# A change to a kernel

A Trainium2 kernel in raw Bass. Each change is traced through the code before it is run; then its result is given, and at the end why.

## The inputs

From the reference program:

~~~python
D_MODEL = 1024
BATCH = 1
SEQ = 512
DEPTH = 2
DEC_BATCH = 8
DEC_SEQ = 16
PAST_LEN = 1024
CHUNK = 64
Q_BLOCK = 128
N_A_LAYERS = max(1, DEPTH // 2)
N_B_LAYERS = DEPTH - N_A_LAYERS
DH_A = 64
H_A = D_MODEL // (2 * DH_A)
DV_A = 2 * DH_A
H_B = 16
DH_B = D_MODEL // H_B
D_FF = ((8 * D_MODEL + 3 * 256 - 1) // (3 * 256)) * 256
ROPE_THETA = 10000.0
EPS = 1e-6
kernel_name = 'yoco_diffattn_stickbreaking_stream_step'
_drawn_inputs = setup_inputs
def setup_inputs(seed: int = 0) -> dict:
    key = jax.random.key(seed)
    ks = jax.random.split(key, 20)
    def nrm(k, shape, scale=1.0):
        return jax.random.normal(k, shape, jnp.float32) * scale
    qkv_cols = 2 * H_A * 2 * DH_A + H_A * DV_A
    return {
        'x_prompt': nrm(ks[0], (BATCH, SEQ, D_MODEL)),
        'x_sample': nrm(ks[1], (DEC_BATCH, DEC_SEQ, D_MODEL)),
        'cache_k_a': nrm(ks[2], (N_A_LAYERS, DEC_BATCH, PAST_LEN, H_A, 2, DH_A)),
        'cache_v_a': nrm(ks[3], (N_A_LAYERS, DEC_BATCH, PAST_LEN, H_A, DV_A)),
        'cache_k_s': nrm(ks[4], (DEC_BATCH, PAST_LEN, H_B, DH_B)),
        'cache_v_s': nrm(ks[5], (DEC_BATCH, PAST_LEN, H_B, DH_B)),
        'norm_mix_g': 1.0 + nrm(ks[6], (DEPTH, D_MODEL), 0.02),
        'norm_ffn_g': 1.0 + nrm(ks[7], (DEPTH, D_MODEL), 0.02),
        'w_qkv_a': nrm(ks[8], (N_A_LAYERS, D_MODEL, qkv_cols), D_MODEL ** -0.5),
        'q_norm_g_a': 1.0 + nrm(ks[9], (N_A_LAYERS, DH_A), 0.02),
        'k_norm_g_a': 1.0 + nrm(ks[10], (N_A_LAYERS, DH_A), 0.02),
        'lambda_a': nrm(ks[11], (N_A_LAYERS, 4, DH_A), 0.1),
        'subln_g_a': 1.0 + nrm(ks[12], (N_A_LAYERS, DV_A), 0.02),
        'w_o_a': nrm(ks[13], (N_A_LAYERS, H_A * DV_A, D_MODEL), (H_A * DV_A) ** -0.5),
        'kv_norm_g': 1.0 + nrm(ks[14], (D_MODEL,), 0.02),
        'w_kv_s': nrm(ks[15], (D_MODEL, 2 * H_B * DH_B), D_MODEL ** -0.5),
        'w_q_b': nrm(ks[16], (N_B_LAYERS, D_MODEL, H_B * DH_B), D_MODEL ** -0.5),
        'w_o_b': nrm(ks[17], (N_B_LAYERS, H_B * DH_B, D_MODEL), (H_B * DH_B) ** -0.5),
        'w_gate_up': nrm(ks[18], (DEPTH, D_MODEL, 2 * D_FF), D_MODEL ** -0.5),
        'w_down': nrm(ks[19], (DEPTH, D_FF, D_MODEL), D_FF ** -0.5),
    }
def setup_inputs(seed=0):
    import zlib
    import numpy as np
    out = dict(_drawn_inputs(seed))
    spreads = {}
    factors = {'norm_ffn_g': 3.348,
     'q_norm_g_a': 3.154,
     'subln_g_a': 4.008,
     'kv_norm_g': 8.28,
     'cache_k_s': 4.686}
    for name, (base, spread) in spreads.items():
        noise = np.random.default_rng([zlib.crc32(name.encode()), seed]).standard_normal(out[name].shape)
        drawn = base * np.exp(spread * noise) if base else spread * noise
        out[name] = __import__('jax').numpy.asarray(drawn.astype(out[name].dtype))
    for name, factor in factors.items():
        out[name] = (out[name] * factor).astype(out[name].dtype)
    return out
~~~

## The kernel

This version passes the check below. Parts that the changes do not touch are left out, as marked.

~~~python
from contextlib import ExitStack, contextmanager
import numpy as np
import concourse.bass as bass
from concourse import mybir
F32 = mybir.dt.float32
F32R = mybir.dt.float32r
ALU = mybir.AluOpType
ACT = mybir.ActivationFunctionType
AX = mybir.AxisListType
P = 128
D = 1024
KT = D // P
SEQ, DEC_B, DEC_T, PAST = 512, 8, 16, 1024
TOK = SEQ + DEC_B * DEC_T
TT = TOK // P
HALF = TOK // 2
DH = 64
D_FF = ((8 * D + 3 * 256 - 1) // (3 * 256)) * 256
UC = 256
QB = SEQ // P
G = 2
KEYS = PAST + DEC_T
EPS = 1e-6
LAM_INIT = 0.2
SCALE = DH ** -0.5
NEG = -1.0e30
CHUNKS = [8, 8, 6]
# ... lines 28 to 31 left out
G_MIX0, G_FFN0, G_KV, G_MIX1, G_FFN1 = range(5)
class Chain:
    def __init__(self, eng, sem):
        self.eng, self.sem, self.n, self.at = eng, sem, 0, None
    def value(self):
        return self.n if self.at is None else self.at + self.n
    def link(self, ins):
        ins.then_inc(self.sem, 1)
        self.n += 1
        self.eng.wait_ge(self.sem, self.value())
    @contextmanager
    def loop(self, count, steps):
        start = self.n
        with self.eng.Fori(0, count) as i:
            self.at = i * steps if steps else None
            yield i
            assert self.n == start + steps, (self.n - start, steps)
            self.at = None
        self.n = start + count * steps
def program(nc, a_x, a_w, a_ka, a_va, a_ks, a_vs, a_const, a_small, o_y, o_ka, o_va, o_ks, o_vs):
    with ExitStack() as ctx:
        def sem(name):
            return ctx.enter_context(nc.semaphore(name))
        def sb(stack, name, shape, dt=F32):
            return stack.enter_context(nc.sbuf_tensor(name, shape, dt))
        xT = sb(ctx, "xT", [P, KT, TOK])
        work = sb(ctx, "work", [P, KT, TOK])
        qks = sb(ctx, "qks", [P, 2 * KT, P])
# ... lines 60 to 66 left out
        st = sb(ctx, "st", [P, 96])
        rope_c = sb(ctx, "rope_c", [P, 2, TT, DH])
        rope_s = sb(ctx, "rope_s", [P, 2, TT, DH])
        rows = sb(ctx, "rows", [P, 2, TOK])
# ... lines 71 to 80 left out
        with ExitStack() as s:
            qp0 = [sb(s, f"qp0_{x}", [P, 2, SEQ], F32R) for x in ("hi", "lo")]
            kp0 = [sb(s, f"kp0_{x}", [P, SEQ], F32R) for x in ("hi", "lo")]
            vp0 = [sb(s, f"vp0_{x}", [P, QB, P], F32R) for x in ("hi", "lo")]
            wt = [sb(s, f"wt_{x}", [P, 2, 2, QB, P], F32R) for x in ("hi", "lo")]
            pw = sb(s, "pw", [P, 2, 2, SEQ])
# ... lines 87 to 99 stand in the diff
        with ExitStack() as s:
            sb(s, "pad_h", [P, 2 * KT * TOK])
# ... lines 102 to 105 left out
        ps = ctx.enter_context(nc.psum_tensor("ps", [P, 8, 512], F32))
        def sems(prefix, names):
            return {n: sem(f"{prefix}_{n}") for n in names.split()}
# ... lines 109 to 113 left out
        qk = sems("qk", "ev sq ms rstd rot tr tev stored vstored")
# ... lines 115 to 118 left out
        units, u0, m0 = {}, 0, 0
        for name, n, per in order:
            units[name] = (u0, m0, per)
            u0, m0 = u0 + n, m0 + n * per
        UNITS = u0
# ... lines 124 to 134 left out
        def split_lo(dve, ph, j, s):
# ... lines 136 to 139 left out
            nc.vector.tensor_tensor(w_lo[s][:, :, :], w_raw[:, s, :, :], w_hi[s][:, :, :].bitcast(F32),
                                    ALU.subtract).then_inc(lo_done, 1)
        def settle(eng):
            eng.sem_inc(settled, 1)
        def mm3(out, s_hi, s_lo, m_hi, m_lo, first, last):
            nc.tensor.matmul(out, s_hi, m_hi, start=first, stop=False, skip_group_check=True)
# ... lines 146 to 154 stand in the diff
            def act(self, act, x_ready, h_free):
                s = self.s
# ... lines 157 to 165 stand in the diff
                        .then_inc(s["hi"], 1)
# ... lines 167 to 193 stand in the diff
                    last.then_inc(self.s["ms"], 1)
        def token_unit(pe, ph, j, s, ev, ev0, h_ready=None):
            pe.wait_ge(lo_done, j + (units[ph][0] + 1))
# ... lines 197 to 213 left out
        NH = TT * UC // DH
        sumsq, rstd = st[:, 8:8 + NH], st[:, 32:32 + NH]
# ... lines 216 to 243 left out
            nc.vector.tensor_scalar(sumsq, sumsq, 1.0 / DH, EPS, ALU.mult, ALU.add).then_inc(qk["ms"], 1)
# ... lines 245 to 261 left out
        def feature_unit(pe, ph, j, s, m_hi, m_lo, kts, bank0, frees, ready=(), ready_last=()):
# ... lines 263 to 281 left out
        def in_pairs(eng, n, step, chain=None, links=0):
# ... lines 283 to 293 left out
        def residual_pe(pe, ph, j0, x0, m_hi, m_lo, kts, ready=(), ready_last=()):
            def step(j, s):
                first = isinstance(j, int) and j == 0
                frees = [(x_done, j * 2 + (x0 + n - 1)) if not (first and x0 == 0) else None for n in range(2)]
                feature_unit(pe, ph, j + j0, s, m_hi, m_lo, kts, 4, frees,
                             ready if first else (), ready_last if first else ())
# ... lines 300 to 303 left out
            def step(j, s):
                split_lo(dve, ph, j + (j0 + 1), 1 - s)
                for n in range(2):
                    dve.wait_ge(mm, tiles_before(ph, j + j0) + (n + 1))
                    x = xT[:, bass.ds(j * 2 + n, 1), :].rearrange("p a (h c) -> p (a h) c", h=2)
                    nc.vector.tensor_tensor(x, banks(4 + 2 * n), x, ALU.add).then_inc(x_done, 1)
# ... lines 310 to 314 left out
                def step(j, s):
                    first = isinstance(j, int) and j == 0 and f0 == 0
                    frees = [None, None] if first else [(ff["gate"], j + f0), (ff["up"], j + f0)]
                    ready = h_ready if isinstance(j, int) and j == 0 and c == 0 else ()
                    feature_unit(pe, ph, j + j0, s, h_hi, h_lo, KT, 0, frees, ready)
# ... lines 320 to 326 left out
                def step(j, s):
                    split_hi(act, ph, j + (j0 + 1), 1 - s)
                    act.wait_ge(mm, tiles_before(ph, j + j0) + 1)
                    if not (isinstance(j, int) and j + f0 < 2):
                        act.wait_ge(ff["up"], j + (f0 - 1))
                    nc.scalar.activation(sg[:, s, :].rearrange("p (h c) -> p h c", h=2), banks(0),
                                         ACT.Silu).then_inc(ff["gate"], 1)
                    act.wait_ge(ff["up"], j + (f0 + 1))
                    nc.scalar.activation(gu_hi[:, bass.ds(j, 1), :], gu[:, s:s + 1, :], ACT.Copy)\
                        .then_inc(ff["hi"], 1)
# ... lines 337 to 359 left out
        w_flat = [x[1][:, :, :].rearrange("p k c -> p (k c)") for x in (w_hi, w_lo)]
# ... lines 361 to 365 left out
        class Prompt:
            def __init__(self, layer):
                self.b = layer == "B"
                self.s = sems("p" + layer, "zero hi lo s p tr thi tlo pv o" + (" abs ln sub" if self.b else " nm w"))
                self.maps = 2 if self.b else 1
# ... lines 371 to 447 left out
                def step(t, r, i):
                    if nxt := self.ahead(t, r, i, 2):
                        self.pe_s(pe, *nxt)
                    self.pe_t(pe, t, i)
                    if i > 0:
                        self.pe_pv(pe, t, r, i - 1)
                    elif not (isinstance(t, int) and t == 0):
                        self.pe_pv(pe, t - 1, 1 - r, QB - 1)
# ... lines 456 to 530 left out
                    nc.vector.tensor_scalar(m, m, -SCALE, None, ALU.mult).then_inc(s["nm"], 1)
# ... lines 532 to 553 left out
                nc.vector.tensor_tensor(x, z, x, ALU.subtract).then_inc(s["sub"], 1)
# ... lines 555 to 561 left out
            def dve(self, dve, ch):
# ... lines 563 to 567 left out
                            nc.vector.tensor_tensor(lo, src, hi.bitcast(F32), ALU.subtract).then_inc(s["lo"], 1)
# ... lines 569 to 576 left out
                def step(t, r, i):
                    if not (isinstance(t, int) and t == KT - 1) and i in (0, 1):
                        split(t + 1, 1 - r, ((0, 1, 2), (3,))[i])
                    if nxt := self.ahead(t, r, i, 2):
                        scores(dve, ch, *nxt)
                    if not self.b and (nxt := self.ahead(t, r, i, 1)):
# ... lines 583 to 648 stand in the diff
                    last.then_inc(s["s"], 1)
# ... lines 650 to 663 stand in the diff
                            out = ps[0:DEC_T, 5, 0:self.c]
                        if self.b:
                            last = nc.tensor.transpose(out, src, ident)
                        else:
                            last = nc.tensor.matmul(out, src, sel_r[g][:, :], start=True, stop=True,
                                                    skip_group_check=True)
                    last.then_inc(s["wt"], 1)
                def V(b, g):
# ... lines 672 to 688 stand in the diff
                    settle(pe)
                    r = self.r
                    for t in range(KT):
# ... lines 692 to 772 stand in the diff
                    o = ps[:, 5, 256:256 + KT * self.r].rearrange("p (t r) -> p t r", t=KT)
                    dst = work[:, :, bass.ds(b * DEC_T + SEQ, DEC_T)]
                    if self.b:
                        nc.vector.tensor_scalar(dst[0:DH], o[0:DH, :, 0:DEC_T], 1.0, None, ALU.mult)
                        last = nc.vector.tensor_scalar(dst[DH:P], o[DH:P, :, DEC_T:], 1.0, None, ALU.mult)
# ... lines 778 to 784 stand in the diff
            act.wait_ge(*ready)
            def square(m):
                if m >= 2:
                    act.wait_ge(sub["y"], m - 1)
                nc.scalar.activation(sqb[m % 2][:, :, :], work[:, 2 * m:2 * m + 2, :], ACT.Square)\
                    .then_inc(sub["sq"], 1)
            square(0)
            for m in range(KT // 2):
# ... lines 793 to 798 left out
                nc.scalar.activation(h_hi[:, 2 * m:2 * m + 2, :], work[:, 2 * m:2 * m + 2, :], ACT.Copy,
                                     scale=gsub).then_inc(sub["hi"], 1)
# ... lines 801 to 825 left out
        kq = sems("b", "kev vev qev hi lo kstored vstored")
        def kq_pe(pe, ph, ev, ready):
            def step(j, s):
                first = isinstance(j, int) and j == 0
                frees = [None, None] if first else [(ev, j * 2 - 1), (ev, j * 2)]
                feature_unit(pe, ph, j, s, h_hi, h_lo, KT, 0, frees, ready if first else ())
            in_pairs(pe, 4, step)
        def kq_act(act, ph, ev, tile0, scale):
            def step(j, s):
                split_hi(act, ph, j + 1, 1 - s)
                for n in range(2):
# ... lines 837 to 840 left out
                    nc.scalar.activation(qkp[:, t, HALF:SEQ], ps[:, b + 1:b + 2, 0:SEQ - HALF], ACT.Copy,
                                         scale=scale)
# ... lines 843 to 850 stand in the diff
        block = ctx.enter_context(nc.Block())
        @block.sync
        def _(sp_):
            sp_.dma_start(small[:, :], a_small).then_inc(loaded["small"], 16)
            sp_.dma_start(xT[:, :, :], a_x).then_inc(loaded["x"], 16)
            sp_.dma_start(const[:, :], a_const).then_inc(loaded["const"], 16)
            def load(u, s):
                if not isinstance(u, int):
                    sp_.wait_ge(lo_done, u - 1)
# ... lines 860 to 866 stand in the diff
        @block.gpsimd
        def _(pool):
            def store_k(i, j):
                pool.wait_ge(qk["rot"], i + (j + 1))
                settle(pool)
                nc.gpsimd.dma_start(o_ka[:, bass.ds((i + (j - 4)) * UC, UC)].rearrange("(t p) c -> p t c", p=P),
                                    rot).then_inc(qk["stored"], 16)
            with pool.Fori(0, 4) as i:
                store_k(i, 4)
            pool.wait_ge(qk["ev"], 12 * TT)
            nc.gpsimd.dma_start(o_va.rearrange("(t p) c -> p t c", p=P), v5[:, :, :]).then_inc(qk["vstored"], 16)
# ... lines 878 to 884 stand in the diff
            pool.wait_ge(kq["vev"], 4 * TT)
            nc.gpsimd.dma_start(o_vs.rearrange("(t p) c -> p t c", p=P), v5[:, :, :]).then_inc(kq["vstored"], 16)
# ... lines 887 to 893 stand in the diff
            act.wait_ge(loaded["const"], 16)
            nc.scalar.activation(constr[:, :], const[:, 0:C_SEL], ACT.Copy).then_inc(setup["const"], 1)
            act.wait_ge(setup["lam_in"], 1)
            nc.scalar.activation(st[:, 4:6], st[:, 4:6], ACT.Exp).then_inc(setup["lam_exp"], 1)
# ... lines 898 to 924 left out
            norms["mix1"].act(act, (x_done, X_F0), (mm, tiles_before("qb", 0)))
# ... lines 926 to 937 left out
        def _(dve):
# ... lines 939 to 954 left out
            for w in range(2):
# ... lines 956 to 960 left out
                last = nc.vector.tensor_tensor(rope_s[:, w, :, 32:64], sin, g[0], ALU.mult)
# ... lines 962 to 969 left out
                    for s in range(2):
                        qk_dve(dve, ch, i * 2 + (4 * which + 2 + s), s, which)
# ... lines 972 to 978 stand in the diff
            ffn_dve(dve, "ff0", 0)
            norms["kv"].dve(dve)
            in_pairs(dve, 4, lambda j, s: split_lo(dve, "ks", j + 1, 1 - s))
            in_pairs(dve, 4, lambda j, s: split_lo(dve, "vs", j + 1, 1 - s))
# ... lines 983 to 989 stand in the diff
                    .then_inc(kq["lo"], 1)
            residual_dve(dve, "ob", 0)
# ... lines 992 to 994 left out
        def _(pe):
# ... lines 996 to 1002 stand in the diff
                    token_unit(pe, "qkv", i * 2 + k, k % 2, qk["ev"], 0)
# ... lines 1004 to 1010 left out
            pa.pe(pe)
            sa.pe(pe)
# ... lines 1013 to 1032 stand in the diff
    c[:, C_ID:C_ID + P] = np.eye(P)
    c[:, C_MA:C_MA + P] = np.where(r[None, :] // 64 <= r[:, None] // 64, 0.0, NEG)
# ... lines 1035 to 1052 left out
def kernel(x_prompt, x_sample, cache_k_a, cache_v_a, cache_k_s, cache_v_s, norm_mix_g, norm_ffn_g, w_qkv_a,
# ... lines 1054 to 1059 left out
    def ffn_units(layer):
# ... lines 1061 to 1063 left out
        for n in CHUNKS:
            yield units_of(pairs[:, f * UC:(f + n) * UC])
# ... lines 1066 to 1074 stand in the diff
        gains.reshape(5 * KT, P).T, np.asarray(subln_g_a).reshape(P, 1),
        np.broadcast_to(np.concatenate([q_norm_g_a[0], k_norm_g_a[0]]), (P, 2 * DH)),
# ... lines 1077 to 1097 left out
    y, ka, va = split(tokens["y"], D), split(tokens["ka"], 8, 2, DH), split(tokens["va"], 8, P)
    ks, vs = split(tokens["ks"], 16, DH), split(tokens["vs"], 16, DH)
    return (y[0], y[1], ka[0][None], va[0][None], ks[0], vs[0], ka[1][None], va[1][None], ks[1], vs[1])
~~~

## The check

Each version is built for the chip and then run in the instruction-level simulator with its race detector on. The run must end, and the outputs must be finite and agree with the reference within bounds. A version can fail by a data race, a semaphore race, a deadlock, NaN or inf, wrong values, a read of memory that it has not written, or a refusal by the build. The simulator fills memory that was never written with NaN and refuses most reads of bytes that still belong to an earlier tile.

## Change 1, to the kernel above

~~~diff
--- before.py
+++ after.py
@@ -87,13 +87,17 @@
             sb(s, "pad_qkv", [P, 2 * KT * SEQ + TT * D])
             pp = sb(s, "pp", [P, 2, 2, SEQ])
         with ExitStack() as s:
-            kbuf = [sb(s, f"kbuf{g}", [P, 4, PAST]) for g in range(G)]
-            vbuf = [sb(s, f"vbuf{g}", [P, KT, 512]) for g in range(G)]
+            k_raw = sb(s, "k_raw", [P, 2, 4, 512])
+            v_raw = sb(s, "v_raw", [P, 2, 4, 512])
+            v_hi = sb(s, "v_hi", [P, 2, 2, 512], F32R)
+            v_lo = sb(s, "v_lo", [P, 2, 2, 512], F32R)
             sp = [sb(s, f"sp{g}", [P, KEYS]) for g in range(G)]
+            sz = sb(s, "sz", [P, KEYS])
             sw = sb(s, "sw", [P, KEYS])
-            swt = [sb(s, f"swt{g}", [P, KT, P]) for g in range(G)]
+            swt = [[sb(s, f"swt{g}_{x}", [P, KT, P], F32R) for x in ("hi", "lo")] for g in range(G)]
             swn = [sb(s, f"swn{g}", [DEC_T, P]) for g in range(G)]
-            qs = sb(s, "qs", [P, G, 640])
+            qs = [sb(s, f"qs_{x}", [P, G, 640], F32R) for x in ("hi", "lo")]
+            kn = [sb(s, f"kn_{x}", [P, KT, DEC_T], F32R) for x in ("hi", "lo")]
             osb = sb(s, "osb", [32, D])
             vnew = sb(s, "vnew", [DEC_T, G, 512])
             sel_r = [sb(s, f"sel_r{g}", [P, 64]) for g in range(G)]
@@ -146,9 +150,10 @@
             nc.tensor.matmul(out, s_hi, m_lo, start=False, stop=False, skip_group_check=True)
             return nc.tensor.matmul(out, s_lo, m_hi, start=False, stop=last, skip_group_check=True)
         class Norm:
-            def __init__(self, name, gain, again=False):
-                self.gain, self.again = gain, again
-                self.s = sems(name, "hi lo" if again else "sq sum ms mean std rstd y hi lo")
+            s = sems("norm", "sq sum ms mean std rstd y hi lo")
+            def __init__(self, gain, n, full, again=False):
+                self.gain, self.again, self.full, self.n = gain, again, full, n
+                self.ready = (self.s["lo"], (n + 1) * KT)
             def g(self, t):
                 c = S_G + self.gain * KT + t
                 return small[:, c:c + 1]
@@ -157,9 +162,9 @@
                 if not self.again:
                     act.wait_ge(*x_ready)
                     nc.scalar.activation(work[:, :, :], xT[:, :, :], ACT.Square).then_inc(s["sq"], 1)
-                    act.wait_ge(s["mean"], 1)
+                    act.wait_ge(s["mean"], self.full + 1)
                     nc.scalar.activation(rows[:, 1, :], rows[:, 1, :], ACT.Sqrt).then_inc(s["std"], 1)
-                    act.wait_ge(s["y"], 1)
+                    act.wait_ge(s["y"], self.full + 1)
                 act.wait_ge(*h_free)
                 for t in range(KT):
                     nc.scalar.activation(h_hi[:, t, :], work[:, t, :], ACT.Copy, scale=self.g(t))\
@@ -167,27 +172,27 @@
             def dve(self, dve):
                 s = self.s
                 if not self.again:
-                    dve.wait_ge(s["sq"], 1)
+                    dve.wait_ge(s["sq"], self.full + 1)
                     nc.vector.tensor_reduce(rows[:, 0, :], work[:, :, :].rearrange("p k n -> p n k"),
                                             AX.X, ALU.add).then_inc(s["sum"], 1)
-                    dve.wait_ge(s["ms"], 1)
+                    dve.wait_ge(s["ms"], self.full + 1)
                     nc.vector.tensor_scalar(rows[:, 1, :].rearrange("p (h n) -> p h n", h=2),
                                             ps[:, 0:2, 0:HALF], 1.0 / D, EPS, ALU.mult, ALU.add)\
                         .then_inc(s["mean"], 1)
-                    dve.wait_ge(s["std"], 1)
+                    dve.wait_ge(s["std"], self.full + 1)
                     nc.vector.reciprocal(rows[:, 0, :], rows[:, 1, :]).then_inc(s["rstd"], 1)
-                    dve.wait_ge(s["rstd"], 1)
+                    dve.wait_ge(s["rstd"], self.full + 1)
                     nc.vector.tensor_tensor(work[:, :, :], xT[:, :, :],
                                             rows[:, 0, :].unsqueeze(1).broadcast_to([P, KT, TOK]),
                                             ALU.mult).then_inc(s["y"], 1)
                 for t in range(KT):
-                    dve.wait_ge(s["hi"], t + 1)
+                    dve.wait_ge(s["hi"], self.n * KT + (t + 1))
                     nc.vector.scalar_tensor_tensor(h_lo[:, t, :], work[:, t, :], self.g(t),
                                                    h_hi[:, t, :].bitcast(F32), ALU.mult, ALU.subtract)\
                         .then_inc(s["lo"], 1)
             def pe(self, pe):
                 if not self.again:
-                    pe.wait_ge(self.s["sum"], 1)
+                    pe.wait_ge(self.s["sum"], self.full + 1)
                     for h in range(2):
                         last = nc.tensor.matmul(ps[:, h, 0:HALF], ones[:, :],
                                                 rows[:, 0, h * HALF:(h + 1) * HALF], start=True, stop=True)
@@ -583,66 +588,105 @@
                         self.dve_combine(dve, ch, *nxt)
                     self.dve_tlo(dve, t, i)
                 self.walk(dve, start, ch, 16 if self.b else 32, step, lambda: None)
+        k_hl = [x.rearrange("p (s t k) -> p s t k", s=2, t=4) for x in w_flat]
         class Sample:
             def __init__(self, layer, ka, va, vnew_src):
                 self.b = layer == "B"
                 self.ka, self.va, self.vsrc = ka, va, vnew_src
-                self.s = sems("s" + layer, "k0 k1 v0 v1 n0 n1 q s x p wt wev wne pv oev otr o" +
-                              (" ln" if self.b else " nm"))
+                self.s = sems("s" + layer, "zero kr0 kr1 vr0 vr1 n0 n1 qhi q s x p khi klo kused vhi vlo vused "
+                              "wt whi wev wne pv oev otr o" + (" abs ln sub" if self.b else " nm"))
                 self.r = 32 if self.b else DEC_T
                 self.c = P if self.b else 64
-            def schedule(self, eng, chain, links, S, W, V, O):
-                S(0, 0)
-                W(0, 0)
-                loop = chain.loop(DEC_B - 1, links) if chain is not None else eng.Fori(0, DEC_B - 1)
-                with loop as b:
-                    S(b, 1), V(b, 0), W(b, 1)
-                    S(b + 1, 0), V(b, 1), O(b), W(b + 1, 0)
-                b = DEC_B - 1
-                S(b, 1), V(b, 0), W(b, 1), V(b, 1), O(b)
-            def pool(self, pool, k_begin, v_begin):
-                s = self.s
+            def walk(self, eng, chain, links, step, tail):
+                step(0, 0), step(0, 1)
+                loop = chain.loop(DEC_B - 2, links) if chain is not None else eng.Fori(0, DEC_B - 2)
+                with loop as i:
+                    step(i + 1, 0), step(i + 1, 1)
+                step(DEC_B - 1, 0), step(DEC_B - 1, 1)
+                tail()
+            @staticmethod
+            def other(b, g, d):
+                b2, g2 = b + (g + d) // 2, (g + d) % 2
+                return None if isinstance(b2, int) and not 0 <= b2 < DEC_B else (b2, g2)
+            @staticmethod
+            def at_start(b, g=None):
+                return isinstance(b, int) and b == 0 and not g
+            def loads(self, sp_, begin):
+                s = self.s
+                for w in begin:
+                    sp_.wait_ge(*w)
                 def load(b, g):
                     n = b * 2 + g
-                    if not isinstance(b, int):
-                        pool.wait_ge(s["s"], b * 2 + (g - 1))
-                        settle(pool)
-                    nc.gpsimd.dma_start(kbuf[g][:, :, :].rearrange("p t k -> p (t k)"),
-                                        self.ka[bass.ds(n, 1), :, :].rearrange("a p k -> (a p) k"))\
-                        .then_inc(s[f"k{g}"], 16)
-                    if not isinstance(b, int):
-                        pool.wait_ge(s["pv"], b * 2 + (g - 1))
-                        settle(pool)
-                    nc.gpsimd.dma_start(vbuf[g][:, :, :].rearrange("p t k -> p (t k)"),
-                                        self.va[bass.ds(n, 1), :, :].rearrange("a p k -> (a p) k"))\
-                        .then_inc(s[f"v{g}"], 16)
-                    nc.gpsimd.dma_start(vnew[:, g, :], self.vsrc[bass.ds(b * DEC_T + SEQ, DEC_T),
-                                                                 g * 512:(g + 1) * 512])\
-                        .then_inc(s[f"n{g}"], 16)
-                for w in k_begin + v_begin:
+                    for h in range(2):
+                        for raw, src, done, r in ((k_raw, self.ka, s["klo"], s[f"kr{h}"]),
+                                                  (v_raw, self.va, s["vlo"], s[f"vr{h}"])):
+                            if not self.at_start(b, g):
+                                sp_.wait_ge(done, n * 4 + (2 * h - 2))
+                            sp_.dma_start(raw[:, h, :, :].rearrange("p t k -> p (t k)"),
+                                          src[bass.ds(n * 2 + h, 1), :, :].rearrange("a p k -> (a p) k"))\
+                                .then_inc(r, 16)
+                    if not (isinstance(b, int) and b == 0):
+                        sp_.wait_ge(s["pv"], b * 2 + (g - 1))
+                    sp_.dma_start(vnew[:, g, :], self.vsrc[bass.ds(b * DEC_T + SEQ, DEC_T),
+                                                           g * 512:(g + 1) * 512]).then_inc(s[f"n{g}"], 16)
+                load(0, 0), load(0, 1)
+                with sp_.Fori(1, DEC_B) as b:
+                    load(b, 0), load(b, 1)
+            def k_part(self, q):
+                return k_raw[:, q // 2, :, (q % 2) * 256:(q % 2) * 256 + 256]
+            def v_part(self, q):
+                return v_raw[:, q // 2, (q % 2) * 2:(q % 2) * 2 + 2, :]
+            def k_split_hi(self, act, b, g, qs_):
+                s = self.s
+                for q in qs_:
+                    act.wait_ge(s[f"kr{q // 2}"], b * 32 + (g * 16 + 16))
+                    if not (self.at_start(b, g) and q < 2):
+                        act.wait_ge(s["kused"], b * 8 + (g * 4 + q - 1))
+                    nc.scalar.activation(k_hl[0][:, q % 2], self.k_part(q), ACT.Copy).then_inc(s["khi"], 1)
+            def k_split_lo(self, dve, b, g, qs_):
+                s = self.s
+                for q in qs_:
+                    dve.wait_ge(s["khi"], b * 8 + (g * 4 + q + 1))
+                    nc.vector.tensor_tensor(k_hl[1][:, q % 2], self.k_part(q), k_hl[0][:, q % 2].bitcast(F32),
+                                            ALU.subtract).then_inc(s["klo"], 1)
+            def v_split_hi(self, act, b, g, qs_):
+                s = self.s
+                for q in qs_:
+                    act.wait_ge(s[f"vr{q // 2}"], b * 32 + (g * 16 + 16))
+                    if not (self.at_start(b, g) and q < 2):
+                        act.wait_ge(s["vused"], b * 8 + (g * 4 + q - 1))
+                    nc.scalar.activation(v_hi[:, q % 2], self.v_part(q), ACT.Copy).then_inc(s["vhi"], 1)
+            def pool(self, pool, begin):
+                s = self.s
+                for w in begin:
                     pool.wait_ge(*w)
-                load(0, 0)
-                load(0, 1)
-                with pool.Fori(1, DEC_B) as b:
-                    load(b, 0)
-                    load(b, 1)
+                for x in qs:
+                    nc.gpsimd.memset(x[:, :, :].bitcast(F32), 0.0).then_inc(s["zero"], 1)
+                def lo(b, g):
+                    for q in range(4):
+                        pool.wait_ge(s["vhi"], b * 8 + (g * 4 + q + 1))
+                        nc.gpsimd.tensor_tensor(v_lo[:, q % 2], self.v_part(q), v_hi[:, q % 2].bitcast(F32),
+                                                ALU.subtract).then_inc(s["vlo"], 1)
+                with pool.Fori(0, DEC_B) as b:
+                    lo(b, 0), lo(b, 1)
             def pe(self, pe):
                 s = self.s
                 def S(b, g):
                     n = b * 2 + g
-                    pe.wait_ge(s[f"k{g}"], b * 16 + 16)
                     pe.wait_ge(s["q"], b + 1)
-                    if not (isinstance(n, int) and n == 0):
+                    if not self.at_start(b, g):
                         pe.wait_ge(s["x"], n)
-                    for h in range(2):
+                    for q in range(4):
+                        pe.wait_ge(s["klo"], n * 4 + (q + 1))
+                        out = ps[:, q // 2, (q % 2) * 256:(q % 2) * 256 + 256]
                         for t in range(4):
-                            nc.tensor.matmul(ps[:, h, :], qs[:, g, t * P:(t + 1) * P],
-                                             kbuf[g][:, t, h * 512:(h + 1) * 512], start=t == 0, stop=t == 3,
-                                             skip_group_check=True)
+                            last = mm3(out, qs[0][:, g, t * P:(t + 1) * P], qs[1][:, g, t * P:(t + 1) * P],
+                                       k_hl[0][:, q % 2, t, :], k_hl[1][:, q % 2, t, :], t == 0, t == 3)
+                        last.then_inc(s["kused"], 1)
                     for t in range(4):
-                        last = nc.tensor.matmul(ps[:, 2, 0:DEC_T], qs[:, g, t * P:(t + 1) * P],
-                                                qks[:, KT + 4 * g + t, bass.ds(b * DEC_T, DEC_T)],
-                                                start=t == 0, stop=t == 3 and not self.b, skip_group_check=True)
+                        last = mm3(ps[:, 2, 0:DEC_T], qs[0][:, g, t * P:(t + 1) * P],
+                                   qs[1][:, g, t * P:(t + 1) * P], kn[0][:, 4 * g + t, :],
+                                   kn[1][:, 4 * g + t, :], t == 0, t == 3 and not self.b)
                     if self.b:
                         last = nc.tensor.matmul(ps[:, 2, 0:DEC_T], constr[:, 0:P], constr[:, C_MS:C_MS + DEC_T],
                                                 start=False, stop=True, skip_group_check=True)
@@ -650,14 +694,14 @@
                 def W(b, g):
                     n = b * 2 + g
                     pe.wait_ge(s["p"], n + 1)
-                    if not (isinstance(n, int) and n == 0):
+                    if not self.at_start(b, g):
                         pe.wait_ge(s["wev"], n)
                         pe.wait_ge(s["wne"], n)
-                    if not (isinstance(b, int) and b == 0):
-                        pe.wait_ge(s["o"], b) if g == 0 else None
+                    if g == 0 and not self.at_start(b):
+                        pe.wait_ge(s["o"], b)
                     for k in range(KT + 1):
-                        rows = P if k < KT else DEC_T
-                        src = sp[g][:, k * P:k * P + rows]
+                        rows_ = P if k < KT else DEC_T
+                        src = sp[g][:, k * P:k * P + rows_]
                         if k < KT:
                             out = ps[:, 3 + k * self.c // 512, k * self.c % 512:k * self.c % 512 + self.c]
                         else:
@@ -672,17 +716,22 @@
                     n = b * 2 + g
                     pe.wait_ge(s["wev"], n + 1)
                     pe.wait_ge(s["wne"], n + 1)
-                    pe.wait_ge(s[f"v{g}"], b * 16 + 16)
                     pe.wait_ge(s[f"n{g}"], b * 16 + 16)
                     r = self.r
+                    for q in range(4):
+                        pe.wait_ge(s["vlo"], n * 4 + (q + 1))
+                        for t in range(4):
+                            for k in range(2):
+                                kk = 2 * q + k
+                                last = mm3(ps[0:r, 6 + g, t * P:(t + 1) * P],
+                                           swt[g][0][:, kk, t * r:(t + 1) * r], swt[g][1][:, kk, t * r:(t + 1) * r],
+                                           v_hi[:, q % 2, k, t * P:(t + 1) * P], v_lo[:, q % 2, k, t * P:(t + 1) * P],
+                                           q == 0 and t == 0 and k == 0, False)
+                        last.then_inc(s["vused"], 1)
                     for t in range(4):
-                        out = ps[0:r, 6 + g, t * P:(t + 1) * P]
-                        for k in range(KT):
-                            nc.tensor.matmul(out, swt[g][:, k, t * r:(t + 1) * r],
-                                             vbuf[g][:, k, t * P:(t + 1) * P], start=k == 0, stop=False,
-                                             skip_group_check=True)
-                        last = nc.tensor.matmul(out, swn[g][:, t * r:(t + 1) * r], vnew[:, g, t * P:(t + 1) * P],
-                                                start=False, stop=True, skip_group_check=True)
+                        last = nc.tensor.matmul(ps[0:r, 6 + g, t * P:(t + 1) * P], swn[g][:, t * r:(t + 1) * r],
+                                                vnew[:, g, t * P:(t + 1) * P], start=False, stop=t == 3,
+                                                skip_group_check=True)
                     last.then_inc(s["pv"], 1)
                 def O(b):
                     pe.wait_ge(s["oev"], b + 1)
@@ -692,81 +741,124 @@
                         last = nc.tensor.transpose(ps[:, 5, 256 + t * r:256 + (t + 1) * r],
                                                    osb[0:r, t * P:(t + 1) * P], const[0:r, 0:r])
                     last.then_inc(s["otr"], 1)
-                self.schedule(pe, None, 0, S, W, V, O)
+                def step(b, g):
+                    S(b, g)
+                    if two := self.other(b, g, -2):
+                        V(*two)
+                        if g == 1:
+                            O(two[0])
+                    if one := self.other(b, g, -1):
+                        W(*one)
+                def tail():
+                    V(DEC_B - 1, 0), W(DEC_B - 1, 1), V(DEC_B - 1, 1), O(DEC_B - 1)
+                self.walk(pe, None, 0, step, tail)
             def act(self, act, ch):
                 s = self.s
                 z = ps[:, 0:3, :].rearrange("p b c -> p (b c)")[:, 0:KEYS]
-                def S(b, g):
+                def queries(b):
+                    for dst, src in self.q_parts(b, 0):
+                        last = nc.scalar.activation(dst, src, ACT.Copy)
+                    last.then_inc(s["qhi"], 1)
+                def soft1(b, g):
                     n = b * 2 + g
+                    x = sp[g][:, :]
                     if self.b:
-                        act.wait_ge(s["s"], n + 1)
-                        x = sp[g][:, :]
-                        ch.link(nc.scalar.activation(x, z, ACT.Abs))
+                        act.wait_ge(s["x"], n + 1)
+                        nc.scalar.activation(x, sz[:, :], ACT.Abs).then_inc(s["abs"], 1)
+                        act.wait_ge(s["abs"], n + 1)
                         ch.link(nc.scalar.activation(x, x, ACT.Exp, scale=-1.0))
                         nc.scalar.activation(x, x, ACT.Ln, bias=1.0).then_inc(s["ln"], 1)
-                        act.wait_ge(s["x"], n + 1)
-                        nc.scalar.activation(x, sw[:, :], ACT.Exp).then_inc(s["p"], 1)
                     else:
                         act.wait_ge(s["nm"], n + 1)
-                        nc.scalar.activation(sp[g][:, :], z, ACT.Exp, bias=st[:, 16 + g:17 + g], scale=SCALE,
+                        nc.scalar.activation(x, z, ACT.Exp, bias=st[:, 16 + g:17 + g], scale=SCALE,
                                              accum_out=st[:, 18 + g:19 + g]).then_inc(s["x"], 1)
                 def W(b, g):
                     n = b * 2 + g
                     act.wait_ge(s["wt"], n + 1)
-                    if self.b:
-                        for h in range(2):
-                            last = nc.scalar.activation(
-                                swt[g][:, 4 * h:4 * h + 4, :].rearrange("p k c -> p (k c)"),
-                                ps[:, 3 + h, :], ACT.Copy)
-                    else:
-                        last = nc.scalar.activation(swt[g][:, :, 0:64],
-                                                    ps[:, 3, :].rearrange("p (k c) -> p k c", c=64), ACT.Copy)
-                    last.then_inc(s["wev"], 1)
+                    nc.scalar.activation(self.w_part(swt[g][0]), self.w_banks(), ACT.Copy).then_inc(s["whi"], 1)
                 def O(b):
                     act.wait_ge(s["pv"], b * 2 + 2)
                     nc.scalar.activation(osb[0:self.r, :].rearrange("p (h c) -> p h c", h=2),
                                          ps[0:self.r, 6:8, :], ACT.Copy).then_inc(s["oev"], 1)
-                self.schedule(act, ch, 4 if self.b else 0, S, W, lambda b, g: None, O)
-            def dve(self, dve, ch, begin):
+                def step(b, g):
+                    if g == 0:
+                        queries(b)
+                    if self.at_start(b, g):
+                        self.k_split_hi(act, b, g, (0, 1))
+                    self.k_split_hi(act, b, g, (2, 3))
+                    soft1(b, g)
+                    if two := self.other(b, g, -2):
+                        self.v_split_hi(act, *two, (2, 3))
+                        if g == 1:
+                            O(two[0])
+                    if nxt := self.other(b, g, 1):
+                        self.k_split_hi(act, *nxt, (0, 1))
+                    if one := self.other(b, g, -1):
+                        W(*one)
+                        self.v_split_hi(act, *one, (0, 1))
+                    if self.b:
+                        act.wait_ge(s["sub"], b * 2 + (g + 1))
+                        nc.scalar.activation(sp[g][:, :], sw[:, :], ACT.Exp).then_inc(s["p"], 1)
+                def tail():
+                    b = DEC_B - 1
+                    self.v_split_hi(act, b, 0, (2, 3))
+                    W(b, 1)
+                    self.v_split_hi(act, b, 1, (0, 1, 2, 3))
+                    O(b)
+                act.wait_ge(s["zero"], 2)
+                self.walk(act, ch, 2 if self.b else 0, step, tail)
+            def q_parts(self, b, x):
+                for c in range(2):
+                    r = slice(c * DH, (c + 1) * DH)
+                    yield (qs[x][r, :, :].rearrange("p g (t x) -> p g t x", x=160)
+                           [:, :, :, c * DEC_T:(c + 1) * DEC_T],
+                           qks[r, 0:KT, bass.ds(b * DEC_T, DEC_T)].rearrange("p (g t) q -> p g t q", g=G))
+                yield kn[x][:, :, :], qks[:, KT:2 * KT, bass.ds(b * DEC_T, DEC_T)]
+            def w_part(self, x):
+                return x[:, :, 0:self.c]
+            def w_banks(self):
+                return ps[:, 3:3 + KT * self.c // 512, :].rearrange("p b (k c) -> p (b k) c", c=self.c)
+            def dve(self, dve, ch):
                 s = self.s
                 z = ps[:, 0:3, :].rearrange("p b c -> p (b c)")[:, 0:KEYS]
-                for w in begin:
-                    dve.wait_ge(*w)
-                ch.link(nc.vector.memset(qs[:, :, :], 0.0))
-                def S(b, g):
+                def queries(b):
+                    dve.wait_ge(s["qhi"], b + 1)
+                    for (hi, src), (lo, _) in zip(self.q_parts(b, 0), self.q_parts(b, 1)):
+                        last = nc.vector.tensor_tensor(lo, src, hi.bitcast(F32), ALU.subtract)
+                    last.then_inc(s["q"], 1)
+                def soft1(b, g):
                     n = b * 2 + g
-                    if g == 0:
-                        if not (isinstance(b, int) and b == 0):
-                            dve.wait_ge(s["s"], b * 2)
-                        for c in range(2):
-                            r = slice(c * DH, (c + 1) * DH)
-                            last = nc.vector.tensor_scalar(
-                                qs[r, :, :].rearrange("p g (t x) -> p g t x", x=160)
-                                [:, :, :, c * DEC_T:(c + 1) * DEC_T],
-                                qks[r, 0:KT, bass.ds(b * DEC_T, DEC_T)].rearrange("p (g t) q -> p g t q", g=G),
-                                1.0, None, ALU.mult)
-                        last.then_inc(s["q"], 1)
+                    dve.wait_ge(s["s"], n + 1)
+                    if self.b:
+                        nc.vector.tensor_scalar(sz[:, :], z, 1.0, None, ALU.mult).then_inc(s["x"], 1)
+                        dve.wait_ge(s["x"], n + 1)
+                        if not self.at_start(b, g):
+                            dve.wait_ge(s["p"], n)
+                        nc.vector.tensor_scalar(sw[:, :], sz[:, :], 0.0, None, ALU.max)
+                    else:
+                        m = st[:, 16 + g:17 + g]
+                        ch.link(nc.vector.reduce_max(m, z, AX.X))
+                        nc.vector.tensor_scalar(m, m, -SCALE, None, ALU.mult).then_inc(s["nm"], 1)
+                def soft2(b, g):
+                    n = b * 2 + g
                     if self.b:
                         dve.wait_ge(s["ln"], n + 1)
-                        if not (isinstance(n, int) and n == 0):
-                            dve.wait_ge(s["p"], n)
-                        ch.link(nc.vector.tensor_scalar(sw[:, :], z, 0.0, None, ALU.max))
                         x = sw[:, ::-1]
                         ch.link(nc.vector.tensor_tensor_scan(x, sp[g][:, ::-1], x, 0.0, ALU.add, ALU.add))
-                        nc.vector.tensor_tensor(sw[:, :], z, sw[:, :], ALU.subtract).then_inc(s["x"], 1)
+                        nc.vector.tensor_tensor(sw[:, :], sz[:, :], sw[:, :], ALU.subtract).then_inc(s["sub"], 1)
                     else:
-                        dve.wait_ge(s["s"], n + 1)
-                        m, l = st[:, 16 + g:17 + g], st[:, 18 + g:19 + g]
-                        ch.link(nc.vector.reduce_max(m, z, AX.X))
-                        nc.vector.tensor_scalar(m, m, -SCALE, None, ALU.mult).then_inc(s["nm"], 1)
                         dve.wait_ge(s["x"], n + 1)
+                        l = st[:, 18 + g:19 + g]
                         ch.link(nc.vector.reciprocal(l, l))
                         ch.link(nc.vector.tensor_scalar(l, l, coef, None, ALU.mult))
                         nc.vector.tensor_scalar(sel_r[g][:, :], const[:, C_SEL:C_SEL + 64], l, None, ALU.mult)\
                             .then_inc(s["p"], 1)
                 def W(b, g):
                     n = b * 2 + g
-                    dve.wait_ge(s["wt"], n + 1)
+                    dve.wait_ge(s["whi"], n + 1)
+                    nc.vector.tensor_tensor(self.w_part(swt[g][1]), self.w_banks(),
+                                            self.w_part(swt[g][0]).bitcast(F32), ALU.subtract)\
+                        .then_inc(s["wev"], 1)
                     nc.vector.tensor_copy(swn[g][:, 0:self.c], ps[0:DEC_T, 5, 0:self.c]).then_inc(s["wne"], 1)
                 def O(b):
                     dve.wait_ge(s["otr"], b + 1)
@@ -778,7 +870,25 @@
                     else:
                         last = nc.vector.tensor_scalar(dst, o, 1.0, None, ALU.mult)
                     last.then_inc(s["o"], 1)
-                self.schedule(dve, ch, 4 if self.b else 6, S, W, lambda b, g: None, O)
+                def step(b, g):
+                    if g == 0:
+                        queries(b)
+                    if self.at_start(b, g):
+                        self.k_split_lo(dve, b, g, (0, 1))
+                    self.k_split_lo(dve, b, g, (2, 3))
+                    soft1(b, g)
+                    if nxt := self.other(b, g, 1):
+                        self.k_split_lo(dve, *nxt, (0, 1))
+                    if g == 1 and (two := self.other(b, g, -2)):
+                        O(two[0])
+                    if one := self.other(b, g, -1):
+                        W(*one)
+                    soft2(b, g)
+                def tail():
+                    W(DEC_B - 1, 1)
+                    O(DEC_B - 1)
+                dve.wait_ge(s["zero"], 2)
+                self.walk(dve, ch, 2 if self.b else 6, step, tail)
         sub = sems("sub", "sq ms mean std rstd y hi lo")
         sqb = [sg, gu]
         def subnorm_act(act, ready):
@@ -843,8 +953,8 @@
                     nc.scalar.activation(qks[:, t, :], ps[:, b + 1:b + 2, SEQ - HALF:HALF], ACT.Copy,
                                          scale=scale).then_inc(ev, 1)
             in_pairs(act, 4, step)
-        norms = {"mix0": Norm("mix0", G_MIX0), "ffn0": Norm("ffn0", G_FFN0), "kv": Norm("kv", G_KV),
-                 "mix1": Norm("mix1", G_MIX1, again=True), "ffn1": Norm("ffn1", G_FFN1)}
+        norms = {"mix0": Norm(G_MIX0, 0, 0), "ffn0": Norm(G_FFN0, 1, 1), "kv": Norm(G_KV, 2, 2),
+                 "mix1": Norm(G_MIX1, 3, 3, again=True), "ffn1": Norm(G_FFN1, 4, 3)}
         pa, pb = Prompt("A"), Prompt("B")
         sa, sbb = Sample("A", a_ka, a_va, o_va), Sample("B", a_ks, a_vs, o_vs)
         X_OA, X_F0, X_OB = KT, KT * 4, KT * 5
@@ -860,7 +970,19 @@
                 sp_.dma_start(w_raw[:, s, :, :].rearrange("p k c -> p (k c)"),
                               a_w[bass.ds(u, 1), :, :].rearrange("u p c -> (u p) c"))\
                     .then_inc(loaded[f"raw{s}"], 16)
-            in_pairs(sp_, UNITS, load)
+            def some(u0, u1):
+                if u0 == 0:
+                    in_pairs(sp_, u1, load)
+                else:
+                    with sp_.Fori(0, (u1 - u0) // 2) as i:
+                        for s in range(2):
+                            load(i * 2 + (u0 + s), s)
+            first, second = units["oa"][0] + 2, units["ob"][0] + 2
+            some(0, first)
+            sa.loads(sp_, [(qk["vstored"], 16), (pa.s["o"], KT)])
+            some(first, second)
+            sbb.loads(sp_, [(kq["vstored"], 16), (kq["kstored"], 32), (pb.s["o"], KT)])
+            some(second, UNITS)
             sp_.wait_ge(x_done, KT * 8)
             sp_.dma_start(o_y, xT[:, :, :]).then_inc(stored, 16)
             sp_.wait_ge(stored, 16)
@@ -878,7 +1000,7 @@
             pool.wait_ge(mm, tiles_before("oa", 0))
             pa.zero(pool)
             pool.wait_ge(qk["stored"], 64)
-            sa.pool(pool, [(qk["vstored"], 16), (pa.s["o"], KT)], [])
+            sa.pool(pool, [(qk["vstored"], 16), (pa.s["o"], KT)])
             pool.wait_ge(kq["kev"], KT)
             nc.gpsimd.dma_start(o_ks[:, :, 0:SEQ], qkp[:, KT:2 * KT, :]).then_inc(kq["kstored"], 16)
             nc.gpsimd.dma_start(o_ks[:, :, SEQ:TOK], qks[:, KT:2 * KT, :]).then_inc(kq["kstored"], 16)
@@ -887,7 +1009,7 @@
             pool.wait_ge(mm, tiles_before("ob", 0))
             pb.zero(pool)
             pool.wait_ge(kq["kstored"], 32)
-            sbb.pool(pool, [(kq["vstored"], 16), (pb.s["o"], KT)], [])
+            sbb.pool(pool, [(kq["vstored"], 16), (pb.s["o"], KT)])
         @block.scalar
         def _(act):
             ch = Chain(act, act_steps)
@@ -972,7 +1094,7 @@
             for j in range(8, 12):
                 split_lo(dve, "qkv", j + 1, 1 - j % 2)
             pa.dve(dve, ch)
-            sa.dve(dve, ch, [(pa.s["o"], KT), (qk["vstored"], 16)])
+            sa.dve(dve, ch)
             subnorm_dve(dve, ch)
             residual_dve(dve, "oa", 0)
             norms["ffn0"].dve(dve)
@@ -983,7 +1105,7 @@
             norms["mix1"].dve(dve)
             in_pairs(dve, 4, lambda j, s: split_lo(dve, "qb", j + 1, 1 - s))
             pb.dve(dve, ch)
-            sbb.dve(dve, ch, [(pb.s["o"], KT), (kq["vstored"], 16), (kq["kstored"], 32)])
+            sbb.dve(dve, ch)
             for t in range(KT):
                 dve.wait_ge(kq["hi"], t + 1)
                 nc.vector.tensor_tensor(h_lo[:, t, :], work[:, t, :], h_hi[:, t, :].bitcast(F32), ALU.subtract)\
@@ -996,7 +1118,7 @@
             pe.wait_ge(setup["const"], 1)
             pe.wait_ge(setup["done"], 1)
             norms["mix0"].pe(pe)
-            pe.wait_ge(norms["mix0"].s["lo"], KT)
+            pe.wait_ge(*norms["mix0"].ready)
             token_unit(pe, "qkv", 0, 0, qk["ev"], None)
             with pe.Fori(0, 3) as i:
                 for k in (1, 2):
@@ -1013,20 +1135,20 @@
             subnorm_pe(pe)
             residual_pe(pe, "oa", 0, 0, h_hi, h_lo, KT, [(sub["lo"], KT // 2), (sub["mean"], KT // 2)])
             norms["ffn0"].pe(pe)
-            ffn_pe(pe, "ff0", 0, X_OA, [(norms["ffn0"].s["lo"], KT)])
+            ffn_pe(pe, "ff0", 0, X_OA, [norms["ffn0"].ready])
             norms["kv"].pe(pe)
-            kq_pe(pe, "ks", kq["kev"], [(norms["kv"].s["lo"], KT)])
+            kq_pe(pe, "ks", kq["kev"], [norms["kv"].ready])
             pe.wait_ge(kq["kev"], KT)
             def vs_step(j, s):
                 token_unit(pe, "vs", j, s, kq["vev"], None if isinstance(j, int) and j == 0 else 0)
             in_pairs(pe, 4, vs_step)
-            kq_pe(pe, "qb", kq["qev"], [(norms["mix1"].s["lo"], KT), (kq["vev"], 4 * TT)])
+            kq_pe(pe, "qb", kq["qev"], [norms["mix1"].ready, (kq["vev"], 4 * TT)])
             pe.wait_ge(kq["qev"], KT)
             pb.pe(pe)
             sbb.pe(pe)
             residual_pe(pe, "ob", 0, X_F0, h_hi, h_lo, KT, [(kq["lo"], KT)])
             norms["ffn1"].pe(pe)
-            ffn_pe(pe, "ff1", sum(CHUNKS), X_OB, [(norms["ffn1"].s["lo"], KT)])
+            ffn_pe(pe, "ff1", sum(CHUNKS), X_OB, [norms["ffn1"].ready])
 def constants():
     c = np.zeros((P, C_N), np.float32)
     r = np.arange(P)
@@ -1066,9 +1188,9 @@
             yield units_of(w_down[layer][f * P:(f + n) * P])
             f += n
     def keys_of(c):
-        return c.reshape(DEC_B, PAST, G, 4, P).transpose(0, 2, 4, 3, 1).reshape(DEC_B * G, P, 4 * PAST)
+        return c.reshape(DEC_B, 2, 512, G, 4, P).transpose(0, 3, 1, 5, 4, 2).reshape(DEC_B * G * 2, P, 4 * 512)
     def values_of(c):
-        return c.reshape(DEC_B, KT, P, G, 512).transpose(0, 3, 2, 1, 4).reshape(DEC_B * G, P, KT * 512)
+        return c.reshape(DEC_B, 2, 4, P, G, 512).transpose(0, 4, 1, 3, 2, 5).reshape(DEC_B * G * 2, P, 4 * 512)
     x = np.concatenate([np.asarray(x_prompt).reshape(SEQ, D), np.asarray(x_sample).reshape(-1, D)])
     gains = np.stack([norm_mix_g[0], norm_ffn_g[0], kv_norm_g, norm_mix_g[1], norm_ffn_g[1]])
     small = np.concatenate([
~~~

### Trace

1. The hunks in order.
- Buffers: `kbuf`/`vbuf` go; `k_raw`, `v_raw` [P,2,4,512], `v_hi`/`v_lo` [P,2,2,512], `sz`, hi/lo pairs of `swt`, `qs`, and `kn` come.
- Norm: one shared semaphore set "norm", waits offset by `full` and `n`.
- Sample: semaphores `kr0/1 vr0/1 khi klo kused vhi vlo vused whi qhi zero abs sub`; loads move to the sync queue; K split in quarters on ScalarE and VectorE into `k_hl` (views of `w_flat`); V split on ScalarE and GpSimd; products by `mm3`.
- The schedule becomes `walk` with `step(b, g)`.
- Sync block: weight loads cut at `units["oa"][0] + 2` and `units["ob"][0] + 2`.
- Callers: norm ready pairs, `begin` lists. Host: K and V layouts in halves.

2. Space. Removed per partition: kbuf 2·16384, vbuf 2·16384, swt 2·4096, qs 5120, which is 78848 bytes. Added: k_raw 16384, v_raw 16384, v_hi and v_lo 8192 each (2·2·512·4), sz 4160, swt 4·4096 = 16384, qs 2·5120 = 10240, kn 2·512 = 1024, which is 80960. Growth is 2112 bytes; the total cannot be formed because lines 60 to 66 and 71 to 80 are left out.

3. Norm counts. Full norms are mix0 (full 0, n 0), ffn0 (1, 1), kv (2, 2), ffn1 (3, 4); mix1 (n 3) is `again`. `s["mean"]` is waited at full+1 = 1..4. Each `hi` increment is KT per norm, and `self.n * KT + (t + 1)` gives 33..40 for ffn1. `ready` is (n+1)·KT. mix1 sets full=3 but skips those waits. Does PE's `ms` increment happen once per norm? Lines show `last.then_inc(self.s["ms"], 1)` after two matmuls, so once. All counts agree. `s` as a class attribute is evaluated in the class body inside `program`; `sems` is a closure name there, legal.

4. Does reusing `lo` across norms allow an early wait? One engine, VectorE, increments it in order, and each threshold is the total through that norm. Closed by `(n + 1) * KT`.

5. `k_hl = [x.rearrange("p (s t k) -> p s t k", s=2, t=4) for x in w_flat]`. `w_flat` takes `x[1]` of `w_hi` and `w_lo`, [P, KT, UC] = 2048 columns: s 2, t 4, k 256. This is weight slot 1. The weight pipeline keeps the first unit of `oa` split in some slot before the sample phase. Unit counts: qkv is 12, then oa; u0 of oa is 12, even, so its first unit takes slot 0. The `split_lo(dve, "qkv", j + 1, 1 - j % 2)` with j = 11 puts unit 12 in slot 0. Slot 1 was unit 11, read by qkv's last token_unit, finished before `pa` products on the in-order PE. In Prompt, `w_flat` appears at 361-365 and is reused already. For `ob`: ff0 and others before it are even if each phase has an even count (ks 4, vs 4, qb 4, oa 4, FFN chunks 8+8+6 with downs); parity rests on `order`, which is left out.

6. Can ScalarE's first `khi` write to slot 1 race with Prompt's PE reads of that slot? ScalarE passes `act.wait_ge(s["zero"], 2)`, and GpSimd's memsets follow `pool.wait_ge(pa.s["o"], KT)`. That covers every prompt product, since `o` follows the last evacuation. The transitive order runs through GpSimd. VectorE's `dve.wait_ge(s["zero"], 2)` is the same. Good.

7. Memsets. `for x in qs: nc.gpsimd.memset(...).then_inc(s["zero"], 1)`, total 2 on one queue, with waits at 2. Are the waiters on GpSimd itself? `lo` touches v buffers, not qs. Bytes of `qs` overlap Prompt buffers in the stacked region; `pa.s["o"]` at KT covers their readers. `qk["vstored"]` covers v5. For B, qks storing is covered by `pool.wait_ge(kq["kstored"], 32)`; it is read only.

8. Sync: weight prefetch versus cache loads. `first = oa + 2 = 14`; `in_pairs(sp_, 14, load)` loads units 0..13. Loading unit 13 waits `lo_done >= 12`, reached before pa. Then `sa.loads` waits `(qk["vstored"], 16), (pa.s["o"], KT)`. Unit 14 is loaded after the sample loads; its wait needs unit 12's split, which is done. The residual's first step splits 13 then needs 14 later. No cycle. In `some(14, second)`: Fori count (second − 14)/2, `load(i*2 + (u0+s), s)`; u0 even, slot parity preserved provided `second` is even. The non-int wait is `u - 1`, present for all. Units 14 waits lo_done 13, meaning units 0..12 split: raw slot 0 free. Good. Does the raw buffer need `lo_done` of unit u−2, i.e. count u−1? Yes.

9. Cache load waits. `load(b, g)`, n = 2b+g, h: `done >= n*4 + 2h − 2`. For n=1, h=0: klo ≥ 2, quarters 0 and 1 of n=0 done. h=1: ≥ 4. For n=2, h=0: 6. Right. The `at_start` guard covers only n=0. `klo` counts VectorE subtractions, which follow the ScalarE read by `khi`; so both reads have ended. `vlo` is the same through `vhi`. vnew: `pv >= n − 1`, V(n−2) done, for b≥1. Right.

10. Raw waits: `kr{q//2} >= b*32 + g*16 + 16`: n=1 gives 32, n=2 gives 48. Two DMAs on one semaphore in flight? h=0 of n+1 waits on klo of n, which follows kr at n; so at most one is outstanding. `n{g}`: vnew for b+1 waits on pv of b, which needed n{g}. For b=1,g=0 pv ≥ 1. Good.

11. Split pace. `kused >= b*8 + g*4 + q − 1`: n=0,q=2 needs 1, q=3 needs 2; n=1,q=0 needs 3. Correct: quarter index N = 4n+q needs N−1 uses. VectorE's write to `k_hl[1]` waits khi N+1, ordered behind the kused wait. PE waits klo. V: `vused` alike; GpSimd's v_lo follows vhi. GpSimd reads v_hi fp32r through bitcast in SBUF: legal.

12. PE S bank use: quarter outputs bank 0 and 1, columns (q%2)*256. `mm3(out, ..., t == 0, t == 3)` has `start` for both quarters of the same bank. Two accumulation groups in one bank: q=0 completes before q=1 starts, so q=1's clearing touches bits, not q=0's data. Safe. In V the four t groups interleave over q in one bank 6+g: start only at `q == 0 and t == 0 and k == 0`. That is first_mm on the first matmul in the bank; t=1..3 columns find bits cleared and overwrite. For quadrant 0, r = 16 or 32 rows. Safe; the idiom matches the Trainium skill's PSUM page. The last stop at `t == 3`. Good.

13. Does S(n) overwriting banks 0-2 wait for readers of z? `pe.wait_ge(s["x"], n)`. Layer A: `x` is ScalarE's Exp on z, following VectorE's reduce_max via nm. Layer B: `x` is VectorE's copy into sz. z is then free. Good.

14. Layer B: sz reuse. VectorE's next copy (n+1) overwrites sz; readers: ScalarE Abs of n (before ln n, waited), VectorE max and subtract of n. The subtract with `sub` n is earlier on VectorE, complete? Next soft1(n+1) writes sz after `s["s"]` only; the WAR on VectorE's own subtract is a same-engine pair. Between them `k_split_lo` stands, with cross waits: soft1(n+1) comes after k_split_lo(n+1,(2,3)), waiting khi that ScalarE issues after Exp(n), which waited `sub`. So ordered. `sw` max write waits `p >= n`. The max to the scan: `tensor_scalar(sw)` has no increment; the scan follows `ln` wait. Is max→scan a same-engine read-after-write with no semaphore? `nc.vector.tensor_scalar(sw[:, :], sz[:, :], 0.0, None, ALU.max)` has no `then_inc`. The VectorE page says DRAIN does not make a same-engine RAW safe, and one intervening op removes it. Next on VectorE: k_split_lo(nxt,(0,1)), whose completions are signalled. PE→ScalarE→VectorE then W's `whi` wait. VectorE completes in order, and klo increments after the max. Does something wait on those klo before the scan? k_split_lo(nxt, q=1) waits khi from ScalarE, which waits kused, not klo of nxt. W(one) waits whi from wt, which follows p of n−1.

15. Chain on the last unit n=15: nxt is None. VectorE: max; then W(one=14): `whi >= 15`, whose ScalarE W(14) needs wt from PE W(14), p(14). PE's W(14) follows V(13) and S(15), which were before max. W subtract with `wev`, tensor_copy with `wne`; then `ln`, then the scan. PE S(15) done before. O(two=6) also precedes, so ops intervene. At n=0: max, k_split_lo(1,(0,1)), then scan after ln(0). ln follows abs which follows x, incremented by the copy before the max. So at n=0 no semaphore orders max→scan explicitly.

16. Can an order follow otherwise? The code links such pairs everywhere: `ch.link` was used on this very max before the change, and the scan is linked to the subtract. In the new code the links are two: Exp on ScalarE (its own chain) and on VectorE the count `self.walk(dve, ch, 2 if self.b else 6, step, tail)`, per trip of two units: one scan link per unit, 2. Layer A: reduce_max, reciprocal, tensor_scalar: 3 each, 6. Counts agree, so the missing link is deliberate. Would some wait prove completion? VectorE increments after the max: klo (nxt q=0), klo(q=1), `o` (when g is 1 and b ≥ 1), wev, wne. Waiting of VectorE on something downstream of klo(nxt,q=0): k_split_lo(nxt, 1) waits khi, ScalarE's split q=1, waiting kused 4n+4 (the previous unit's quarters). Not downstream.

17. Other unsignalled VectorE pairs: queries lo writes, the last signalled `q`; the earlier two tensor_tensors rely on in-order completion on VectorE, a FIFO engine. In layer A, `sumsq`-like `m` scale follows a link; nm signals. Whether the detector treats in-order completion as enough for a RAW with intervening instructions is the question. Old passing layer B had the max linked directly because the scan came next. Here at every n at least two VectorE instructions stand between; n=0 has two splits. The page states that one intervening operation removes staleness when measured, but names it an observation; the page also says a compiler treats a same-engine RAW as needing a semaphore.

18. ScalarE neighbours. `soft1`: Abs waits x; Abs increments abs and is waited; Exp linked; Ln signals ln. Final Exp writes sp[g] after `sub`. sp[g] rewritten at n+2 by Abs: readers PE W(n). ScalarE at n+2 comes after W(n) via wt. Good. Layer A's Exp to sp[g] alike; st slots per g, l rewritten after sel_r product: same VectorE and `x`/nm ordering. sel_r[g] read by PE W(n), rewritten at n+2 after whi. Good.

19. Deadlock scan. ScalarE step n: split K(n, 2,3) needs kused from S(n) quarters 0,1; PE S(n) needs klo and x(n). ScalarE V split (two, 2,3) needs vused of V(n−2), PE issues it after S(n). V needs vlo from GpSimd, free running. k(nxt 0,1) needs kused 4n+3, 4n+4 by S(n). W(n−1) on PE after V(n−2); wt then. O needs pv, and precedes; PE's O waits oev, VectorE's O otr, then PE W waits `o >= b` at g=0: W(b,0) is issued at step (b,1), after O(b−1). Good. V(n) swt rewriting: W(n+2) evacuation writes swt[g] after PE V(n), ordered through wt after V(n+1). No cycle.

20. Banks: W in layer B uses 3,4 and 5 cols 0:128; O writes bank 5 cols 256+. PE only; VectorE reads bank 5 (wne, o) while PE writes? PE O(b) transpose into bank 5 comes after V(b,1), which waited wne of 2b+1. PE W waits o. ScalarE reads bank 3/4 for whi, VectorE reads after whi. The O of bank 6/7: V(b,0) for the next b start after pv read? V(b+1,0) follows O(b), waiting oev. Good.

21. Weighing. Every wait count and slot closes. The one open spot is the unlinked `sw` maximum read by `tensor_tensor_scan` with the same engine's instructions between; on even units nothing printed waits on its completion before the scan, whereas the code links every such pair elsewhere, including this one earlier. That holds on every even layer B unit, so a detector that demands a semaphore would report a data race there. One path remains: `ln(n)` needs only x(n), incremented by the copy ahead of the maximum, so it does not cover it. On even units W(n−1)'s `whi` rests on PE W(n−1), issued after S(n), also ahead. The forecast is a data race on `sw`, with a pass possible if VectorE's intervening instructions count as order.

Verdict before the run: it fails with a data race (chance of passing: 50 in 100).

### Result

The version deadlocked.

~~~text
DeadlockException: Deadlock detected!
simulate(): machine quiescent with 52 timeline(s) still parked — deadlock:
  core 0 I-1110: parked on SemWait { wait: SyncWait { sync_type: semaphore, id: 181, ant_name: Some("sA_kr1"), wait_mode: sem_ge_imm, wait_value: Some(32), wait_reg: None }, receive_overhead_ns: 4 }
  core 0 I-368: parked on SemWait { wait: SyncWait { sync_type: semaphore, id: 194, ant_name: Some("sA_vhi"), wait_mode: sem_ge_reg, wait_value: None, wait_reg: Some("Pool_tmp_365") }, receive_overhead_ns: 35 }
  core 0 I-4027: parked on SemWait { wait: SyncWait { sync_type: semaphore, id: 191, ant_name: Some("sA_khi"), wait_mode: sem_ge_imm, wait_value: Some(7), wait_reg: None }, receive_overhead_ns: 7 }
[cut]
~~~

## Why change 1 failed

Another version passed the same check. Against the failing version:

~~~diff
--- before.py
+++ after.py
@@ -615,23 +615,33 @@
                 s = self.s
                 for w in begin:
                     sp_.wait_ge(*w)
-                def load(b, g):
+                def half(b, g, h, raw, src, lo, done):
                     n = b * 2 + g
+                    if not self.at_start(b, g):
+                        sp_.wait_ge(lo, n * 4 + (2 * h - 2))
+                    sp_.dma_start(raw[:, h, :, :].rearrange("p t k -> p (t k)"),
+                                  src[bass.ds(n * 2 + h, 1), :, :].rearrange("a p k -> (a p) k")).then_inc(done, 16)
+                def load(kb, vb, g):
                     for h in range(2):
-                        for raw, src, done, r in ((k_raw, self.ka, s["klo"], s[f"kr{h}"]),
-                                                  (v_raw, self.va, s["vlo"], s[f"vr{h}"])):
-                            if not self.at_start(b, g):
-                                sp_.wait_ge(done, n * 4 + (2 * h - 2))
-                            sp_.dma_start(raw[:, h, :, :].rearrange("p t k -> p (t k)"),
-                                          src[bass.ds(n * 2 + h, 1), :, :].rearrange("a p k -> (a p) k"))\
-                                .then_inc(r, 16)
-                    if not (isinstance(b, int) and b == 0):
-                        sp_.wait_ge(s["pv"], b * 2 + (g - 1))
-                    sp_.dma_start(vnew[:, g, :], self.vsrc[bass.ds(b * DEC_T + SEQ, DEC_T),
+                        if kb is not None:
+                            half(kb, g, h, k_raw, self.ka, s["klo"], s[f"kr{h}"])
+                        if vb is not None:
+                            half(vb, g, h, v_raw, self.va, s["vlo"], s[f"vr{h}"])
+                    if vb is None:
+                        return
+                    if not self.at_start(vb):
+                        sp_.wait_ge(s["pv"], vb * 2 + (g - 1))
+                    sp_.dma_start(vnew[:, g, :], self.vsrc[bass.ds(vb * DEC_T + SEQ, DEC_T),
                                                            g * 512:(g + 1) * 512]).then_inc(s[f"n{g}"], 16)
-                load(0, 0), load(0, 1)
-                with sp_.Fori(1, DEC_B) as b:
-                    load(b, 0), load(b, 1)
+                for g in range(G):
+                    load(0, None, g)
+                for g in range(G):
+                    load(1, 0, g)
+                with sp_.Fori(2, DEC_B) as b:
+                    for g in range(G):
+                        load(b, b - 1, g)
+                for g in range(G):
+                    load(None, DEC_B - 1, g)
             def k_part(self, q):
                 return k_raw[:, q // 2, :, (q % 2) * 256:(q % 2) * 256 + 256]
             def v_part(self, q):
@@ -834,7 +844,7 @@
                         dve.wait_ge(s["x"], n + 1)
                         if not self.at_start(b, g):
                             dve.wait_ge(s["p"], n)
-                        nc.vector.tensor_scalar(sw[:, :], sz[:, :], 0.0, None, ALU.max)
+                        ch.link(nc.vector.tensor_scalar(sw[:, :], sz[:, :], 0.0, None, ALU.max))
                     else:
                         m = st[:, 16 + g:17 + g]
                         ch.link(nc.vector.reduce_max(m, z, AX.X))
@@ -888,7 +898,7 @@
                     W(DEC_B - 1, 1)
                     O(DEC_B - 1)
                 dve.wait_ge(s["zero"], 2)
-                self.walk(dve, ch, 2 if self.b else 6, step, tail)
+                self.walk(dve, ch, 4 if self.b else 6, step, tail)
         sub = sems("sub", "sq ms mean std rstd y hi lo")
         sqb = [sg, gu]
         def subnorm_act(act, ready):
~~~

The sync queue issues loads in order: K half 0, V half 0, K half 1, V half 1. For unit 1 (b 0, g 1), V half 0 sits behind `sp_.wait_ge(done, n * 4 + (2 * h - 2))`, which is `vlo` >= 2: unit 0's first two V quarters must be split. K half 1 of unit 1 comes after that wait.

ScalarE makes those quarters only in step (0, 1), at `self.v_split_hi(act, *one, (0, 1))`. Earlier in that step stands `self.k_split_hi(act, b, g, (2, 3))`, which waits `kr1` >= 0·32 + 1·16 + 16 = 32, the unloaded half. The cycle is sync on `vlo`, GpSimd on `vhi`, ScalarE on `kr1`. The message shows `sA_kr1` at 32, a Pool wait on `sA_vhi`, and `sA_khi` at 7, which is VectorE at n 1, q 2 (4 + 2 + 1). The sync wait itself is not in the printed part.

The rule comes from the code: a queue must not block on a later product of the engine waiting for its next load. The repair's `half` and `load(kb, vb, g)` run K one batch ahead of V, which breaks the cycle: a cure. A chip would hang too, since the DMA page says a DMA's semaphore wait happens on the issuing sequencer.

The trace in hindsight. Step 19 failed. It listed "ScalarE V split (two, 2,3) needs vused of V(n−2)" and "V needs vlo from GpSimd, free running", then closed with "No cycle". The sync queue was left out. Step 9 checked each load threshold and step 10 each count, but neither set the load order against ScalarE's order. Writing out `load(0, 1)` beside `step(0, 1)` shows it: `vlo` >= 2 before K half 1, `kr1` >= 32 before any V split. GpSimd was not free running; it waits on `vhi`. Step 21 carried the miss on by calling the `sw` maximum "the one open spot".

Step 15 also errs: S(15) precedes the maximum through `s`, but V(13) comes after S(15) on PE and nothing quoted puts it before the maximum.

The forecast race on `sw` is a separate layer B matter, not run here, since the stop came in layer A. The passing version lacks it: the maximum is under `ch.link`, and `walk` counts 4. The VectorE page says the DRAIN does not make such a read safe, though one intervening op removed the staleness measured.

To carry over. When several streams share one in-order load queue with a wait before each refill, write the queue's first trips beside each consumer's order and check that no blocked load stands ahead of one its releaser needs first.
